# A change to a kernel

A Trainium2 kernel in Tile. Each change is traced through the code before it is run; then its result is given, and at the end why.

## The inputs

From the reference program:

~~~python
D_MODEL = 1024
BATCH = 1
SEQ = 2048
DEPTH = 2
PLE_DIM = 256
RET_HEADS = 4
RET_HEAD_DIM = 128
SB_HEADS = 4
SB_HEAD_DIM = 128
RET_WIDTH = RET_HEADS * RET_HEAD_DIM
SB_WIDTH = SB_HEADS * SB_HEAD_DIM
EVEN_WIDTH = RET_WIDTH + SB_WIDTH
EVEN_PROJ = 4 * RET_WIDTH + 4 * SB_WIDTH
RET_CHUNK = 128
SB_BLOCK = 128
ROPE_BASE = 10000.0
RWKV_HEAD_DIM = 64
RWKV_HEADS = D_MODEL // RWKV_HEAD_DIM
DECAY_LORA = 64
ICLR_LORA = 64
VRES_LORA = 32
N_EVEN = (DEPTH + 1) // 2
N_ODD = DEPTH // 2
N_VRES = max(N_ODD - 1, 0)
RMS_EPS = 1e-6
GN_EPS = 1e-5
LNX_EPS = 64e-5
kernel_name = "hybrid_retention_stickbreak_rwkv7_ple"
_drawn_inputs = setup_inputs
def setup_inputs(seed: int = 0) -> dict:
    key = jax.random.key(seed)
    ks = jax.random.split(key, 32)
    nrm = lambda kk, shape, s: jax.random.normal(kk, shape, jnp.float32) * s
    uni = lambda kk, shape: jax.random.uniform(kk, shape, jnp.float32)
    D = D_MODEL
    return {
        "x": nrm(ks[0], (BATCH, SEQ, D), 1.0),
        "p": nrm(ks[1], (DEPTH, BATCH, SEQ, PLE_DIM), 1.0),
        "norm_gain": 1.0 + nrm(ks[2], (DEPTH, D), 0.1),
        "final_gain": 1.0 + nrm(ks[3], (D,), 0.1),
        "ple_proj": nrm(ks[4], (DEPTH, PLE_DIM, D), PLE_DIM ** -0.5),
        "ple_gate": nrm(ks[5], (DEPTH, D, D), D ** -0.5),
        "even_w_in": nrm(ks[6], (N_EVEN, D, EVEN_PROJ), D ** -0.5),
        "even_w_out": nrm(ks[7], (N_EVEN, EVEN_WIDTH, D), EVEN_WIDTH ** -0.5),
        "ret_gn_gain": 1.0 + nrm(ks[8], (N_EVEN, RET_WIDTH), 0.1),
        "odd_mu": uni(ks[9], (N_ODD, 6, D)),
        "odd_w_in": nrm(ks[10], (N_ODD, 4, D, D), D ** -0.5),
        "odd_w_out": nrm(ks[11], (N_ODD, D, D), D ** -0.5),
        "rwkv_w0": -6.0 + 5.0 * uni(ks[12], (N_ODD, D)),
        "rwkv_w1": nrm(ks[13], (N_ODD, D, DECAY_LORA), D ** -0.5),
        "rwkv_w2": nrm(ks[14], (N_ODD, DECAY_LORA, D), 0.1 * DECAY_LORA ** -0.5),
        "rwkv_a0": nrm(ks[15], (N_ODD, D), 0.1),
        "rwkv_a1": nrm(ks[16], (N_ODD, D, ICLR_LORA), D ** -0.5),
        "rwkv_a2": nrm(ks[17], (N_ODD, ICLR_LORA, D), 0.1 * ICLR_LORA ** -0.5),
        "rwkv_v0": 1.0 + nrm(ks[18], (N_VRES, D), 0.1),
        "rwkv_v1": nrm(ks[19], (N_VRES, D, VRES_LORA), D ** -0.5),
        "rwkv_v2": nrm(ks[20], (N_VRES, VRES_LORA, D), 0.1 * VRES_LORA ** -0.5),
        "rwkv_k_k": 0.85 + nrm(ks[21], (N_ODD, D), 0.1),
        "rwkv_k_a": 1.0 + nrm(ks[22], (N_ODD, D), 0.1),
        "rwkv_r_k": nrm(ks[23], (N_ODD, RWKV_HEADS, RWKV_HEAD_DIM), 0.1),
        "rwkv_lnx_gain": 1.0 + nrm(ks[24], (N_ODD, D), 0.1),
        "rwkv_lnx_bias": nrm(ks[25], (N_ODD, D), 0.02),
    }
def setup_inputs(seed=0):
    import zlib
    import numpy as np
    out = dict(_drawn_inputs(seed))
    spreads = {}
    factors = {'rwkv_w1': 8.0,
     'rwkv_w2': 8.0,
     'rwkv_a0': 3.966,
     'rwkv_a1': 3.974,
     'rwkv_a2': 4.009,
     'rwkv_lnx_bias': 8.0}
    for name, (base, spread) in spreads.items():
        noise = np.random.default_rng([zlib.crc32(name.encode()), seed]).standard_normal(out[name].shape)
        drawn = base * np.exp(spread * noise) if base else spread * noise
        out[name] = __import__('jax').numpy.asarray(drawn.astype(out[name].dtype))
    for name, factor in factors.items():
        out[name] = (out[name] * factor).astype(out[name].dtype)
    return out
~~~

## The kernel

This version passes the check below. Parts that the changes do not touch are left out, as marked.

~~~python
import math
from contextlib import ExitStack
import numpy as np
import concourse.bass as bass
import concourse.tile as tile
from concourse import mybir
F32 = mybir.dt.float32
F32R = mybir.dt.float32r
AF = mybir.ActivationFunctionType
ALU = mybir.AluOpType
PSUM = bass.MemoryType.PSUM
DRAM = bass.MemoryType.DRAM
P = 128
D = 1024
S = 2048
NB = D // P
HT = 1024
NHALF = S // HT
TB = 512
NTB = HT // TB
NTT = HT // P
RH = 4
SH = 4
NH = 16
C = 64
# ... lines 26 to 45 left out
def constants():
    p = np.arange(P)
    c = np.zeros((P, C_N), np.float32)
    c[:, C_ID : C_ID + P] = np.eye(P)
    c[:, C_RET : C_RET + P] = p[:, None] <= p[None, :]
    c[:, C_SB : C_SB + P] = np.where(p[None, :] < p[:, None], 0.0, NEG)
    s, t = (p % C)[:, None], np.arange(C)[None, :]
    c[:, C_ST : C_ST + C] = s < t
    c[:, C_IN : C_IN + C] = s <= t
    c[:, C_OFF : C_OFF + C] = s // 32 < t // 32
    c[:, C_SEL] = p < 64
    c[:, C_SEL + 1] = p >= 64
    g = 1.0 - 2.0 ** (-5.0 - np.arange(RH))
    c[:, C_QS : C_QS + RH] = g[None, :] ** (p - (P - 1.0))[:, None]
    c[:, C_KS : C_KS + RH] = QK * g[None, :] ** (P - 1.0 - p)[:, None]
    c[:, C_SCAN : C_SCAN + TB] = (np.arange(TB) % C != 0)[None, :]
    inv = (10000.0 ** (-np.arange(64) / 64)).astype(np.float32)
    ang = (np.arange(S, dtype=np.float32)[:, None] * inv[None, :]).astype(np.float64)
# ... lines 64 to 71 stand in the diff
        for it in list(live):
            for _ in range(it[1]):
                try:
                    next(it[0])
                except StopIteration:
                    live.remove(it)
                    break
class Trunk:
    def __init__(self, ctx, tc, ins, out):
        self.ctx, self.tc, self.nc, self.i, self.out = ctx, tc, tc.nc, ins, out
        nc = self.nc
        pool = lambda name, bufs, **kw: ctx.enter_context(tc.tile_pool(name=name, bufs=bufs, **kw))
        self.cst = pool("cst", 1)
        self.dr = pool("dr", 1, space=DRAM)
        self.n = 0
        k = self.cst.tile([P, C_N], F32, name="k")
        nc.sync.dma_start(k, ins["c_mat"])
        self.k = k
        self.ident = k[:, C_ID : C_ID + P]
        self.identr = self.cst.tile([P, P], F32R, name="identr")
        nc.scalar.copy(self.identr, self.ident)
        self.sbmask = self.cst.tile([P, P], F32R, name="sbmask")
        nc.scalar.copy(self.sbmask, k[:, C_SB : C_SB + P])
        self.ones = self.cst.tile([P, 1], F32, name="ones")
        nc.gpsimd.memset(self.ones, 1.0)
# ... lines 97 to 99 left out
        self.ssacc = self.cst.tile([P, HT], F32, name="ssacc")
        self.gstate = self.cst.tile([P, RH, P], F32, name="gstate")
# ... lines 102 to 104 left out
        self.pc = self.cst.tile([P, NB, HT // C], F32, name="pc")
        self.dd = {}
    def open_dense(self, es):
        pool = lambda name, bufs: es.enter_context(self.tc.tile_pool(name=name, bufs=bufs))
        self.wraw, self.wp, self.act = pool("wraw", 2), pool("wp", 5), pool("act", 16)
    def u(self, s):
        self.n += 1
        return f"{s}_{self.n}"
    def load_vectors(self):
        nc, i = self.nc, self.i
        rows = [
# ... lines 116 to 126 left out
        with self.tc.tile_pool(name="vl", bufs=1) as vl, self.tc.tile_pool(name="vps", bufs=1, space=PSUM) as vps:
            t = vl.tile([n, P], F32, name="vrows")
            nc.gpsimd.memset(t, 0.0)
            for j, src in rows:
                nc.sync.dma_start(t[j * NB : (j + 1) * NB, :], src.rearrange("(b p) -> b p", p=P))
            nc.sync.dma_start(t[V_GN * NB : V_GN * NB + RH, :], i["ret_gn_gain"][0].rearrange("(b p) -> b p", p=P))
            ps = vps.tile([P, n], F32, name="vt")
            nc.tensor.transpose(ps, t, self.ident[:n, :n])
# ... lines 135 to 137 left out
        nc.vector.tensor_scalar(self.omu, v[:, V_MU * NB : (V_MU + 6) * NB], -1.0, 1.0, op0=ALU.mult, op1=ALU.add)
        self.oka = self.cst.tile([P, NB], F32, name="oka")
        nc.vector.tensor_scalar(self.oka, v[:, V_KA * NB : (V_KA + 1) * NB], -1.0, 1.0, op0=ALU.mult, op1=ALU.add)
    def col(self, which, b):
        return self.vec[:, which * NB + b : which * NB + b + 1]
    def split(self, src, hi, lo, lo_eng=None):
        nc = self.nc
        nc.scalar.copy(hi, src)
        (lo_eng or nc.vector).tensor_tensor(lo, src, hi.bitcast(F32), op=ALU.subtract)
    def weights(self, src, shape):
        nc = self.nc
        raw = self.wraw.tile(shape, F32, tag="wraw", name=self.u("wraw"))
        for dst, s in src(raw):
            nc.sync.dma_start(dst, s)
        hi = self.wp.tile(shape, F32R, tag="whi", name=self.u("whi"))
        lo = self.wp.tile(shape, F32R, tag="wlo", name=self.u("wlo"))
        self.split(raw, hi, lo, nc.gpsimd)
# ... lines 155 to 164 left out
    def mm3(self, ps, a, b, first, last):
        nc = self.nc
        nc.tensor.matmul(ps, a[0], b[0], start=first, stop=False)
        nc.tensor.matmul(ps, a[0], b[1], start=False, stop=False)
        nc.tensor.matmul(ps, a[1], b[0], start=False, stop=last)
    def proj_T(self, w, acts, evac, psp, nb=NB, m=P):
        pss = [psp.tile([P, TB], F32, tag="proj", name=self.u("pj")) for _ in range(NTB)]
# ... lines 172 to 187 left out
            pss = [psp.tile([P, TB], F32, tag="proj", name=self.u("pj")) for _ in range(2)]
# ... lines 189 to 210 left out
        nc.vector.tensor_scalar(v, src, scale, eps, op0=ALU.mult, op1=ALU.add)
# ... lines 212 to 218 left out
    def l0_norm(self, w):
# ... lines 220 to 222 left out
        with tc.tile_pool(name="n0", bufs=2) as sb, tc.tile_pool(name="n0p", bufs=2, space=PSUM) as psp:
            for tb in range(NTB):
                xs = []
                rbp = psp.tile([P, TB], F32, tag="rb", name=self.u("rbp"))
                for j in range(4):
# ... lines 228 to 231 left out
                    st = sb.tile([P, 1], F32, tag="st", name=self.u("st"), bufs=4)
# ... lines 233 to 255 left out
    def retention(self, w):
        nc, tc = self.nc, self.tc
        wi = self.i["even_w_in"][0]
        with ExitStack() as es:
            pool = lambda n, b, **kw: es.enter_context(tc.tile_pool(name=n, bufs=b, **kw))
            sb = pool("rt", 2)
            pj = pool("rtj", 4, space=PSUM)
            pq = pool("rtq", 2, space=PSUM)
            po = pool("rto", 2, space=PSUM)
            rope = sb.tile([P, NTT, 192], F32, name=self.u("rope"), tag="rope", bufs=1)
            nc.sync.dma_start(rope, self.i["c_rope"][w * HT : (w + 1) * HT, :].rearrange("(t p) c -> p t c", p=P))
            def load(h):
                res = []
                for b0 in range(0, NB, 2):
                    res.append(
# ... lines 271 to 284 left out
            def head(h, ws):
                on = sb.tile([P, NTT, P], F32, tag="on", name=self.u("on"))
                sg = sb.tile([P, NTT, P], F32, tag="sg", name=self.u("sg"))
                st = sb.tile([P, NTT, 6], F32, tag="bst", name=self.u("bst"))
                mv = sb.tile([P, NTT, 2], F32, tag="mv", name=self.u("mv"))
                gc = (1.0 - 2.0 ** (-5.0 - h)) ** P
                def tok(t, ps):
                    qk = sb.tile([P, 2, 2, 64], F32, tag="qk", name=self.u("qk"))
                    nc.scalar.activation(qk[:, 0], ps[:, 0:128], AF.Copy, scale=self.k[:, C_QS + h : C_QS + h + 1])
                    nc.scalar.activation(qk[:, 1], ps[:, 128:256], AF.Copy, scale=self.k[:, C_KS + h : C_KS + h + 1])
# ... lines 295 to 299 left out
                    cosb = rope[:, t, 0:64].unsqueeze(1).unsqueeze(1).to_broadcast([P, 2, 2, 64])
                    sinb = rope[:, t, 64:192].rearrange("p (h f) -> p h f", h=2).unsqueeze(1).to_broadcast([P, 2, 2, 64])
                    nc.vector.tensor_tensor(ra, qk, cosb, op=ALU.mult)
                    nc.gpsimd.tensor_tensor(rb, qk[:, :, ::-1, :], sinb, op=ALU.mult)
                    nc.vector.tensor_tensor(ra, ra, rb, op=ALU.add)
# ... lines 305 to 308 left out
                    tp = pq.tile([P, 4, P], F32, tag="tp", name=self.u("tp"))
                    nc.tensor.transpose(tp[:, 0], rf[:, 0:128], self.ident)
                    nc.tensor.transpose(tp[:, 1], rf[:, 128:256], self.ident)
                    qkT = sb.tile([P, 2, P], F32, tag="qkT", name=self.u("qkT"))
                    nc.scalar.copy(qkT, tp[:, 0:2])
                    yield
                    nc.tensor.matmul(tp[:, 2], qkT[:, 1], qkT[:, 0], start=True, stop=True)
                    sT = sb.tile([P, P], F32, tag="sT", name=self.u("sT"))
                    nc.vector.tensor_tensor(sT, tp[:, 2], self.k[:, C_RET : C_RET + P], op=ALU.mult)
                    yield
                    ob = po.tile([P, 2, P], F32, tag="ob", name=self.u("ob"))
# ... lines 320 to 322 left out
                    nc.vector.scalar_tensor_tensor(self.gstate[:, h], ob[:, 1], gc, tst, op0=ALU.mult, op1=ALU.add)
                    nc.vector.bn_stats(st[:, t], ob[:, 0])
                    nc.vector.bn_aggr(mv[:, t], st[:, t])
                    nc.scalar.copy(on[:, t], ob[:, 0])
                    yield
                queue = []
                for _ in self.proj_N(ws, self.hn, lambda t, ps: queue.append(tok(t, ps)), pj):
# ... lines 330 to 335 left out
                rs = self.rsqrt(sb, mv[:, :, 1], 1.0, GN_EPS, NTT, "rs")
                mx = self.dr.tile([P, HT], F32, name=self.u("mx"))
                self.mixed[h] = mx
                yield
                for q in range(2):
                    tp = pq.tile([P, 4, P], F32, tag="tp", name=self.u("tq"))
                    for j in range(4):
# ... lines 343 to 347 left out
                        nc.tensor.transpose(tp[:, j], on[:, t], self.ident)
                        yield
                    mo = sb.tile([P, TB], F32, tag="mo", name=self.u("mo"))
                    nc.scalar.activation(mo, tp.rearrange("p a b -> p (a b)"), AF.Copy, scale=self.col(V_GN, h))
                    nc.sync.dma_start(mx[:, q * TB : (q + 1) * TB], mo)
                    yield
            yield from chain(lambda h=h: head(h, load(h)) for h in range(RH))
    def stick(self, w):
        nc, tc, dd = self.nc, self.tc, self.dd
        wi = self.i["even_w_in"][0]
# ... lines 358 to 367 stand in the diff
                def evac(t, ps):
                    vt = sb.tile([P, 2, 512], F32R, tag="pst", name=self.u("vt"))
                    self.split(ps, vt[:, 0], vt[:, 1])
                    for j in range(2):
                        nc.sync.dma_start(dd["v", w][j, :, t], vt[:, j].bitcast(F32))
                yield from self.proj_N(ws, self.hn, evac, pj)
            def proj(h):
                for nm, c0 in (("k", 2560), ("q", 2048), ("g", 3584)):
                    wt = self.w_cols(wi, c0 + h * P)
                    dd[nm, h, w] = self.dr.tile([1 if nm == "g" else 2, P, HT], F32, name=self.u("d" + nm))
                    def evac(t, ps):
                        dst = dd[nm, h, w]
                        sl = slice(t * TB, (t + 1) * TB)
                        st = sb.tile([P, 2, TB], F32R, tag="pst", name=self.u("pst"))
                        hi, lo = st[:, 0], st[:, 1]
                        if nm == "k":
                            self.split(ps, hi, lo)
                        elif nm == "q":
                            nc.scalar.activation(hi, ps, AF.Copy, scale=QK)
                            nc.vector.scalar_tensor_tensor(
                                lo, ps, QK, hi.bitcast(F32), op0=ALU.mult, op1=ALU.subtract
                            )
                        else:
                            nc.scalar.copy(hi.bitcast(F32), ps)
# ... lines 392 to 497 stand in the diff
        with ExitStack() as es:
            pool = lambda n, b, **kw: es.enter_context(tc.tile_pool(name=n, bufs=b, **kw))
            hp = pool("tlh", 16)
            sb = pool("tl", 2)
            pj = pool("tlj", 4, space=PSUM)
            pp = pool("tlp", 2, space=PSUM)
            pt = pool("tlt", 2, space=PSUM)
            wt = self.w_cols(w_out, 0)
            mx = self.new_acts()
            for d in range(NB):
                for t in range(NTB):
                    sl = slice(t * TB, (t + 1) * TB)
                    m = sb.tile([P, TB], F32, tag="m", name=self.u("m"))
                    nc.sync.dma_start(m, mixed(d, sl))
                    if gates(d, sl) is not None:
# ... lines 513 to 516 left out
                    self.split(m, mx[d][0][:, sl], mx[d][1][:, sl], nc.gpsimd)
            hs = [tuple(hp.tile([P, HT], F32R, tag="hp", name=self.u("hp")) for _ in range(2)) for _ in range(NB)]
            for ob in range(NB):
                def evac(t, ps):
                    sl = slice(t * TB, (t + 1) * TB)
                    r = sb.tile([P, TB], F32, tag="r", name=self.u("r"))
                    nc.sync.dma_start(r, resid[ob][:, sl])
                    nc.vector.tensor_tensor(r, ps, r, op=ALU.add)
                    self.split(r, hs[ob][0][:, sl], hs[ob][1][:, sl], nc.gpsimd)
                nwt = self.w_cols(w_out, (ob + 1) * P) if ob + 1 < NB else None
                for _ in self.proj_T(wt, mx, evac, pj):
                    pass
                wt = nwt
            pT = self.new_acts(2)
            for q in range(NTB):
                tps = [pt.tile([P, 4, P], F32, tag="pt", name=self.u("pt")) for _ in range(2)]
                for j in range(4):
                    r0 = w * HT + (q * 4 + j) * P
                    pr = sb.tile([P, PLE], F32, tag="m", name=self.u("pr"))
                    nc.sync.dma_start(pr, i["p"][l, 0, r0 : r0 + P, :])
                    for d in range(2):
                        nc.tensor.transpose(tps[d][:, j], pr[:, d * P : (d + 1) * P], self.ident)
                sl = slice(q * TB, (q + 1) * TB)
                for d in range(2):
                    self.split(tps[d].rearrange("p a b -> p (a b)"), pT[d][0][:, sl], pT[d][1][:, sl])
            h1 = []
            for ob in range(NB):
                wg = self.w_cols(i["ple_gate"][l], ob * P)
                wq = self.w_cols(i["ple_proj"][l], ob * P, nb=2)
                if l == 0:
                    h1.append(self.dr.tile([P, HT], F32, name=self.u("h1")))
                else:
                    h1.append(self.act.tile([P, HT], F32, tag="act", name=self.u("h2")))
                def evac(t, ps):
                    sl = slice(t * TB, (t + 1) * TB)
                    g = sb.tile([P, TB], F32, tag="g", name=self.u("g"))
                    nc.scalar.activation(g, ps, AF.Sigmoid)
                    q = pp.tile([P, TB], F32, tag="pp", name=self.u("pp"))
                    for d in range(2):
                        self.mm3(
# ... lines 557 to 560 left out
                    nc.gpsimd.tensor_tensor(
                        o, hs[ob][0][:, sl].bitcast(F32), hs[ob][1][:, sl].bitcast(F32), op=ALU.add
                    )
                    nc.vector.tensor_tensor(o, o, g, op=ALU.add)
                    if ob == 0:
                        nc.scalar.activation(self.ssacc[:, sl], o, AF.Square)
                    else:
                        nc.scalar.activation(g, o, AF.Square)
                        nc.gpsimd.tensor_tensor(self.ssacc[:, sl], self.ssacc[:, sl], g, op=ALU.add)
                    if l == 0:
                        nc.sync.dma_start(h1[ob][:, sl], o)
                    else:
                        nc.scalar.activation(h1[ob][:, sl], o, AF.Copy, scale=self.col(V_GF, ob))
                for _ in self.proj_T(wg, hs, evac, pj):
                    pass
            if l == 0:
                return h1
            rs = self.token_rstd(sb, pt)
            for t in range(NTT):
                o = [sb.tile([P, TB], F32, tag="o", name=self.u("fo")) for _ in range(2)]
                for q in range(2):
                    tp = pt.tile([P, 4, P], F32, tag="pt", name=self.u("ft"))
                    for j in range(4):
                        nc.tensor.transpose(tp[:, j], h1[q * 4 + j][:, t * P : (t + 1) * P], self.ident)
# ... lines 585 to 591 left out
        ps = psp.tile([P, NTT], F32, tag="pt", name=self.u("ssp"))
# ... lines 593 to 595 left out
    def l1_proj(self, w, h1):
        nc, tc, i = self.nc, self.tc, self.i
        wi = i["odd_w_in"][0]
        dr = lambda shp, nm: self.dr.tile(shp, F32, name=self.u(nm))
# ... lines 600 to 606 left out
        with ExitStack() as es:
# ... lines 608 to 611 left out
            pj = pool("pjj", 4, space=PSUM)
# ... lines 613 to 617 left out
                rbp = pj.tile([P, TB], F32, tag="proj", name=self.u("rbp"))
# ... lines 619 to 641 left out
            def mix(p):
                xs = []
                for d in range(NB):
# ... lines 645 to 647 left out
                    for t in range(NTB):
                        a = sb.tile([P, TB], F32, tag="mxa", name=self.u("mxa"), bufs=2)
                        sl = slice(t * TB, (t + 1) * TB)
                        nc.scalar.activation(
# ... lines 652 to 654 left out
                            scale=self.omu[:, p * NB + d : p * NB + d + 1],
# ... lines 656 to 668 left out
            def run(p, evacs, xs):
                wt = self.w_cols(wi[p], 0)
                for ob in range(NB):
                    nwt = self.w_cols(wi[p], (ob + 1) * P) if ob + 1 < NB else None
                    yield from self.proj_T(wt, xs, evacs(ob), pj)
                    wt = nwt
# ... lines 675 to 677 left out
            ssp = pst.tile([P, NTT, NH], F32, tag="pt", name=self.u("ssk"))
# ... lines 679 to 707 left out
            pm = [pj.tile([P, TB], F32, tag="proj", name=self.u("pm")) for _ in range(NTB)]
# ... lines 709 to 747 left out
            bnp = pst.tile([P, NTT, 2, NB], F32, tag="pt", name=self.u("bnp"))
            def prep():
# ... lines 750 to 755 left out
                for ob in range(NB):
                    for t in range(NTB):
                        sl = slice(t * TB, (t + 1) * TB)
                        T = lambda tag, **kw: sb.tile([P, TB], F32, tag=tag, name=self.u(tag), **kw)
                        cs = lambda x: x.rearrange("p (c t) -> p c t", t=C)
# ... lines 761 to 786 left out
                        for j in range(4):
                            nc.tensor.matmul(
                                rnp[:, j * P : (j + 1) * P],
                                rnx[:, j].rearrange("p a b -> p (a b)"),
                                self.ident,
# ... lines 792 to 796 left out
                        nc.vector.tensor_tensor_scan(
                            L, self.k[:, C_SCAN : C_SCAN + TB], sg, 0.0, op0=ALU.mult, op1=ALU.add
# ... lines 799 to 801 left out
                        nc.scalar.activation(pw[:, :, 1 : C + 1], cs(L), AF.Exp, scale=-DEC)
                        nc.gpsimd.tensor_copy(self.pc[:, ob, t * NC : (t + 1) * NC], pw[:, :, C])
                        en = T("sg")
                        nc.scalar.activation(en, L, AF.Exp, scale=DEC)
                        yield
                        kp = T("kp")
                        nc.vector.tensor_scalar(
                            kp, a, self.col(V_KA, ob), self.oka[:, ob : ob + 1], op0=ALU.mult, op1=ALU.add
                        )
                        nc.gpsimd.tensor_tensor(kp, kp, k, op=ALU.mult)
                        nc.vector.scalar_tensor_tensor(k, k, self.col(V_KK, ob), rnp, op0=ALU.mult, op1=ALU.mult)
                        rk = T("L")
                        nc.vector.scalar_tensor_tensor(rk, kp, self.col(V_RK, ob), r, op0=ALU.mult, op1=ALU.mult)
# ... lines 815 to 825 left out
                        nc.vector.tensor_tensor(ar[:, :, 0], cs(k), pw[:, :, 0:C], op=ALU.mult)
                        nc.gpsimd.tensor_tensor(ar[:, :, 1], cs(r), pw[:, :, 1 : C + 1], op=ALU.mult)
                        nc.vector.tensor_tensor(a, a, k, op=ALU.mult)
                        for par in range(2):
                            hs = slice(64 * par, 64 * par + 64)
                            nc.vector.tensor_tensor(kb[hs, :, par], cs(a)[hs], cs(en)[hs], op=ALU.mult)
                            nc.gpsimd.tensor_tensor(kb[hs, :, 1 - par], cs(kp)[hs], cs(en)[hs], op=ALU.mult)
# ... lines 833 to 835 left out
            def dense():
                yield from v_proj()
                yield from g_proj()
            interleave((dense(), 2), (prep(), 1))
            bon = sb.tile([P, NTT, 2, NB], F32, tag="a", name=self.u("bon"))
            nc.scalar.copy(bon, bnp)
# ... lines 842 to 844 left out
    def recur(self, w, es, lean=False):
        nc, tc, i = self.nc, self.tc, self.i
        yT = self.dr.tile([P, NB, HT], F32, name=self.u("yT"))
        pool = lambda n, b, **kw: es.enter_context(tc.tile_pool(name=n, bufs=b, **kw))
        one = pool("rc1", 1)
        sb = pool("rc", 2)
        pg = pool("rcg", 1 if lean else 2, space=PSUM)
        pt = pool("rct", 1 if lean else 3, space=PSUM)
        px = pool("rcx", 1 if lean else 2, space=PSUM)
        py = pool("rcy", 1, space=PSUM)
        dr = pool("rcd", 2, space=DRAM)
        ahead = 3 if lean else 4
        m_st, m_off = self.k[:, C_ST : C_ST + P], self.k[:, C_OFF : C_OFF + C]
        half = lambda par: slice(64 * par, 64 * par + 64)
        NCH = HT // C
        st = [{} for _ in range(NCH)]
        T = lambda tag, shape, bufs: sb.tile(shape, F32, tag=tag, name=self.u(tag), bufs=bufs)
        lnx = []
        for nm in ("rwkv_lnx_gain", "rwkv_lnx_bias"):
            t = one.tile([P, NB, C], F32, name=self.u("lnx"))
            for par in range(2):
                src = i[nm][0].rearrange("(o s c) -> s o c", s=2, c=C)[par]
                nc.sync.dma_start(t[half(par)], src.unsqueeze(0).to_broadcast([C, NB, C]))
            lnx.append(t)
        bonus = one.tile([P, NCH, NB], F32, name=self.u("bon"))
        for par in range(2):
            nc.sync.dma_start(bonus[half(par)], self.d_b[par].rearrange("(c t) o -> t c o", t=C))
# ... lines 872 to 879 stand in the diff
            for par in range(2):
                nc.sync.dma_start(d["xr"][half(par), par], self.d_ar[half(par), :, s])
            d["kb"] = T("kb", [P, NB, 2, C], ahead - 1)
            nc.sync.dma_start(d["kb"], self.d_kb[:, :, s])
        def load_v(s):
            d = st[s]
            d["w"] = T("w", [P, 2, 2, NB, C], 2)
            for par in range(2):
# ... lines 888 to 890 left out
        def gram(s):
            d = st[s]
# ... lines 893 to 896 left out
            else:
                d["na"] = st[s - 1]["na"]
            na = d["na"]
            for g in range(2):
                obs = slice(4 * g, 4 * g + 4)
                for par in range(2):
# ... lines 903 to 908 left out
                    bc = lambda m: m.unsqueeze(1).to_broadcast([64, 4, m.shape[1]])
# ... lines 910 to 912 left out
                    nc.scalar.activation(na[br, obs, c], ps[br, :, 0:C], AF.Copy, scale=-1.0)
# ... lines 914 to 916 left out
            nc.gpsimd.tensor_tensor(
                d["aoff"], na[:, :, c], m_off.unsqueeze(1).to_broadcast([P, NB, C]), op=ALU.mult
            )
            yield
        def base(p):
            na = st[2 * p]["na"].rearrange("p o c t -> p (o c) t")
            nad = dr.tile([4, 16, 32, 32], F32, tag="nad", name=self.u("nad"))
            for b in range(4):
                o = (b % 2) * 32
                nc.sync.dma_start(nad[b].rearrange("u r t -> r u t"), na[b * 32 : (b + 1) * 32, :, o : o + 32])
# ... lines 927 to 941 stand in the diff
                            wb[:, j, m + 1 :], nb[:, m, m + 1 :], wb[:, j, m : m + 1], wb[:, j, m + 1 :],
                            op0=ALU.mult, op1=ALU.add,
                        )
                else:
                    nc.vector.tensor_tensor(
                        pr[:, :k, :n],
                        nb[:, m, m + 1 :].unsqueeze(1).to_broadcast([P, k, n]),
                        wb[:, :k, m : m + 1].to_broadcast([P, k, n]),
                        op=ALU.mult,
                    )
# ... lines 952 to 958 stand in the diff
                nc.sync.dma_start(by_q[q], wb[q::2])
            tdiag = tds[p % 2].rearrange("p o c t -> p (o c) t")
            for b in range(4):
                o = (b % 2) * 32
                nc.sync.dma_start(
                    tdiag[b * 32 : (b + 1) * 32, :, o : o + 32],
                    td[b * 16 : (b + 1) * 16].rearrange("u r t -> r u t"),
                )
            yield "scatter"
        def heads(ps, lhs, rhs):
# ... lines 969 to 973 left out
        def kbt(s):
            d = st[s]
            d["kbt"] = T("kbt", [P, NB, P], 2)
            for g in range(2):
                ps = pt.tile([P, 4, P], F32, tag="t", name=self.u("kt"))
                for j in range(4):
                    nc.tensor.transpose(ps[:, j], d["kb"][:, 4 * g + j].rearrange("p a b -> p (a b)"), self.ident)
                nc.scalar.copy(d["kbt"][:, 4 * g : 4 * g + 4], ps)
                yield
        def chunk(s):
            d = st[s]
# ... lines 985 to 994 left out
            nc.scalar.copy(xs, ps)
            yield
            ps = pt.tile([P, NB, C], F32, tag="t", name=self.u("f"))
            heads(ps, d["aoff"], t32)
            f = T("f", [P, NB, C], 1)
            nc.scalar.copy(f, ps)
            yield
            ps = pt.tile([P, NB, C], F32, tag="t", name=self.u("tt"))
            heads(ps, f, tdiag)
            tt = T("tt", [P, NB, C], 1)
            nc.vector.tensor_tensor(tt, ps, tdiag, op=ALU.add)
# ... lines 1006 to 1009 left out
            heads(ps, tt, xs)
            for par in range(2):
                nc.scalar.activation(uv[half(par), par], ps[half(par)], AF.Copy, scale=-1.0)
# ... lines 1013 to 1021 left out
            for par in range(2):
                hs = half(par)
                nx = self.sstate if s == NCH - 1 else st[s + 1]["w"][:, 0, par]
                nc.vector.tensor_tensor(tmp[hs], ps[hs], sv[hs, par], op=ALU.add)
                (nc.gpsimd if par else nc.vector).tensor_tensor(
                    nx[hs], tmp[hs], self.pc[hs, :, s].unsqueeze(2).to_broadcast([64, NB, C]), op=ALU.mult
# ... lines 1028 to 1038 left out
            nc.scalar.copy(y, ps)
            vt = d["vt"] = T("vt", [P, NB, C], 2)
            for par in range(2):
                nc.sync.dma_start(
                    vt[half(par)].rearrange("t o f -> t (o f)"), self.d_v[par, s * C : (s + 1) * C, :]
                )
            yield
        def post(s):
            d = st[s]
            y, vt = d["y"], d["vt"]
            bc = lambda x: x.unsqueeze(2).to_broadcast([P, NB, C])
            mean, var = T("mean", [P, NB], 2), T("var", [P, NB], 2)
            sq = T("sq", [P, NB, C], 1)
            nc.vector.tensor_reduce(mean, y, axis=mybir.AxisListType.X, op=ALU.add)
# ... lines 1053 to 1056 left out
            nc.vector.tensor_reduce(var, sq, axis=mybir.AxisListType.X, op=ALU.add)
# ... lines 1058 to 1060 left out
            nc.gpsimd.tensor_tensor(vt, vt, bc(bonus[:, s]), op=ALU.mult)
            nc.gpsimd.tensor_tensor(y, y, lnx[0], op=ALU.mult)
            nc.vector.tensor_tensor(vt, vt, lnx[1], op=ALU.add)
            yield
            nc.vector.tensor_tensor(y, y, vt, op=ALU.add)
            yield
            ps = pt.tile([P, 4, P], F32, tag="t", name=self.u("yt"))
            for j in range(4):
                nc.tensor.transpose(ps[:, j], y[:, 2 * j : 2 * j + 2].rearrange("p a b -> p (a b)"), self.ident)
            if s % 2 == 0:
                d["yo"] = T("yo", [P, 4, 2, 2, C], 1)
            else:
                d["yo"] = st[s - 1]["yo"]
            nc.scalar.copy(d["yo"][:, :, :, s % 2], ps.rearrange("p a (s t) -> p a s t", s=2))
            if s % 2:
                ts = slice((s - 1) * C, (s + 1) * C)
                for o2 in range(2):
                    for par in range(2):
                        nc.sync.dma_start(
                            yT[half(par), o2::2, ts],
# ... lines 1081 to 1083 left out
        def main():
            load_v(0)
            w0 = st[0]["w"]
# ... lines 1087 to 1090 left out
            for s in range(3):
                yield from gram(s)
# ... lines 1093 to 1095 left out
                if s == 0:
                    yield from kbt(s)
            yield from b
            b, ps_ = None, None
            for s in range(NCH):
# ... lines 1101 to 1119 left out
                yield from go("qbggbpqbgbqbpgbqgbkbpkqbpbqbpb")
                for n in "gkpq":
                    if n in gens:
                        for _ in gens[n]:
                            yield
                if s % 2 == 0:
                    b = base(s // 2 + 1) if s + 2 < NCH else None
                    if b:
                        yield next(b)
                elif "b" in gens:
                    for _ in gens["b"]:
                        yield
                    b = None
# ... lines 1133 to 1146 stand in the diff
                    lambda d, sl: self.mixed[d][:, sl],
# ... lines 1148 to 1160 stand in the diff
        try:
            next(queue[0])
        except StopIteration:
            queue.pop(0)
def pipeline(gens, n, depth):
    live = []
    for g in gens:
        for _ in range(n):
            next(g)
            yield
        live.append(g)
        if len(live) > depth:
            for _ in live.pop(0):
                yield
    for g in live:
        for _ in g:
            yield
# ... lines 1178 to 1196 left out
    "odd_mu", "odd_w_in", "odd_w_out", "rwkv_w0", "rwkv_w1", "rwkv_w2", "rwkv_a0", "rwkv_a1", "rwkv_a2",
    "rwkv_k_k", "rwkv_k_a", "rwkv_r_k", "rwkv_lnx_gain", "rwkv_lnx_bias",
]
def build(tc, ins, out):
    with ExitStack() as ctx:
        Trunk(ctx, tc, ins, out).run()
def kernel(**inputs):
    import concourse.bacc as bacc
    from concourse.bass_utils import run_bass_kernel_spmd
# ... lines 1206 to 1212 stand in the diff
        ins[name] = nc.dram_tensor(f"in_{name}", a.shape, mybir.dt.from_np(a.dtype), kind="ExternalInput").ap()
    out = nc.dram_tensor("out_0", (1, S, D), F32, kind="ExternalOutput").ap()
    with tile.TileContext(nc) as tc:
        build(tc, ins, out)
    r = run_bass_kernel_spmd(nc, [arrays], core_ids=[0])
    return r.results[0]["out_0"]
~~~

## The check

Each version is built for the chip and then run in the instruction-level simulator with its race detector on. The run must end, and the outputs must be finite and agree with the reference within bounds. A version can fail by a data race, a semaphore race, a deadlock, NaN or inf, wrong values, a read of memory that it has not written, or a refusal by the build. The simulator fills memory that was never written with NaN and refuses most reads of bytes that still belong to an earlier tile. Tile gives a tile its slot at its first write; tiles of one tag take their slots in the order in which the code first writes them, while other ready work may be reordered; a deadlock over slots is found when the kernel is built.

## Change 1, to the kernel above

~~~diff
--- before.py
+++ after.py
@@ -64,8 +64,7 @@
     rope = np.concatenate([np.cos(ang), -np.sin(ang), np.sin(ang)], 1).astype(np.float32)
     row = 2 * np.arange(16)[None, :, None] + (p % 2)[:, None, None]
     col = np.arange(32)[None, None, :]
-    m32 = np.stack([row < col, row == col], 1).astype(np.float32)
-    return c, rope, m32
+    return c, rope, (row == col).astype(np.float32)
 def interleave(*gens):
     live = [[g, n] for g, n in gens]
     while live:
@@ -358,10 +357,7 @@
         with ExitStack() as es:
             pool = lambda n, b, **kw: es.enter_context(tc.tile_pool(name=n, bufs=b, **kw))
             sb = pool("sk", 2)
-            pj = pool("skj", 2, space=PSUM)
-            pz = pool("skz", 2, space=PSUM)
-            pt = pool("skt", 2, space=PSUM)
-            po = pool("sko", 2, space=PSUM)
+            pj = pool("skj", 4 if w else 2, space=PSUM)
             def vproj():
                 ws = [self.w_rows(wi, b0, 3072) for b0 in range(0, NB, 2)]
                 dd["v", w] = self.dr.tile([2, P, NTT, 512], F32, name=self.u("dv"))
@@ -392,106 +388,118 @@
                         for j in range(dst.shape[0]):
                             nc.sync.dma_start(dst[j, :, sl], st[:, j].bitcast(F32))
                     yield from self.proj_T(wt, self.hn, evac, pj)
-            def attn(h):
-                mx = self.dr.tile([P, HT], F32, name=self.u("mx"))
-                self.mixed[RH + h] = mx
-                kv = {}
-                for g in (0, 1) if w == 0 else (2, 1, 0, 3):
-                    g0 = (g % 2) * 512
-                    kt = sb.tile([P, 2, 512], F32R, tag="kg", name=self.u("kg"), bufs=4)
-                    nc.gpsimd.dma_start(kt, dd["k", h, g // 2][:, :, g0 : g0 + 512].rearrange("j p t -> p j t"))
-                    vt = sb.tile([P, 2, 4, P], F32R, tag="vg", name=self.u("vg"), bufs=4)
-                    for j in range(2):
-                        nc.gpsimd.dma_start(
-                            vt[:, j], dd["v", g // 2][j, :, (g % 2) * 4 : (g % 2) * 4 + 4, h * P : (h + 1) * P]
-                        )
-                    kv[g] = (kt, vt)
-                def unit(qp, g, st):
-                    i0 = w * NTT + qp * 2
-                    carry = st["carry"]
-                    kt, vt = kv[g]
-                    ts = slice(qp * 256, (qp + 1) * 256)
-                    if "q" not in st:
-                        st["q"] = sb.tile([P, 2, 256], F32R, tag="q", name=self.u("q"))
-                        nc.gpsimd.dma_start(st["q"], dd["q", h, w][:, :, ts].rearrange("j p t -> p j t"))
-                    q = st["q"]
-                    nk = [min(4, i0 + qi - 4 * g + 1) for qi in range(2)]
-                    wt = []
-                    for qi in range(2):
-                        kw = nk[qi] * P
-                        qc = slice(qi * P, (qi + 1) * P)
-                        z = pz.tile([P, 512], F32, tag="z", name=self.u("z"))
-                        nc.tensor.matmul(z[:, :kw], q[:, 0, qc], kt[:, 0, :kw], start=True, stop=False)
-                        nc.tensor.matmul(z[:, :kw], q[:, 0, qc], kt[:, 1, :kw], start=False, stop=False)
-                        if i0 + qi - 4 * g < 4:
-                            nc.tensor.matmul(z[:, kw - P : kw], self.identr, self.sbmask, start=False, stop=False)
-                        nc.tensor.matmul(z[:, :kw], q[:, 1, qc], kt[:, 0, :kw], start=False, stop=True)
-                        z = z[:, :kw]
-                        be = sb.tile([P, 512], F32, tag="be", name=self.u("be"), bufs=4)[:, :kw]
-                        om = sb.tile([P, 512], F32, tag="om", name=self.u("om"), bufs=2)[:, :kw]
-                        rr = sb.tile([P, 513], F32, tag="rr", name=self.u("rr"), bufs=3)
-                        nc.scalar.activation(om, z, AF.Sigmoid, scale=-1.0)
-                        nc.scalar.activation(be, z, AF.Sigmoid)
-                        if carry[qi] is None:
-                            nc.gpsimd.memset(rr[:, kw : kw + 1], 1.0)
-                        else:
-                            nc.gpsimd.tensor_copy(rr[:, kw : kw + 1], carry[qi])
-                        nc.vector.tensor_tensor_scan(
-                            rr[:, 0:kw][:, ::-1],
-                            om[:, ::-1],
-                            self.ones.to_broadcast([P, kw]),
-                            rr[:, kw : kw + 1],
-                            op0=ALU.mult,
-                            op1=ALU.mult,
-                        )
-                        carry[qi] = rr[:, 0:1]
-                        nc.gpsimd.tensor_tensor(be, be, rr[:, 1 : kw + 1], op=ALU.mult)
-                        c = be
-                        wt.append(c)
-                        yield
-                    wT = [sb.tile([P, 4, 256], F32R, tag=f"wT{j}", name=self.u("wT")) for j in range(2)]
-                    for qi in range(2):
-                        n = nk[qi]
-                        tp = pt.tile([P, 4, P], F32, tag="tp", name=self.u("tp"))
-                        for j in range(n):
-                            nc.tensor.transpose(tp[:, j], wt[qi][:, j * P : (j + 1) * P], self.ident)
-                        cs = slice(qi * P, (qi + 1) * P)
-                        self.split(tp[:, :n], wT[0][:, :n, cs], wT[1][:, :n, cs])
-                        yield
-                    if "ot" not in st:
-                        st["ot"] = po.tile([P, 256], F32, tag="ot", name=self.u("ot"))
-                    ot = st["ot"]
-                    last = nk[1] - 1
-                    for j in range(nk[1]):
-                        cs = slice(0 if j < nk[0] else P, 256)
-                        self.mm3(
-                            ot[:, cs],
-                            (vt[:, 0, j], vt[:, 1, j]),
-                            (wT[0][:, j, cs], wT[1][:, j, cs]),
-                            g == (i0 + 1) // 4 and j == 0,
-                            g == 0 and j == last,
-                        )
-                    if g == 0:
-                        mo = sb.tile([P, 256], F32, tag="mo", name=self.u("mo"))
-                        nc.scalar.copy(mo, ot)
-                        nc.sync.dma_start(mx[:, ts], mo)
-                    yield
-                units = []
-                for qp in range(4):
-                    st = {"carry": [None, None]}
-                    units += [unit(qp, g, st) for g in range((w * NTT + qp * 2 + 1) // 4, -1, -1)]
-                yield from pipeline(units, 2, 1)
             for _ in vproj():
                 pass
             for _ in proj(0):
                 pass
-            for h in range(SH):
-                a = attn(h)
+            if w:
+                for h in range(1, SH):
+                    for _ in proj(h):
+                        pass
+                return
+            for h, a in enumerate(self.attention(w, es)):
                 if h + 1 < SH:
-                    interleave((a, 1 if w == 0 else 3), (proj(h + 1), 1))
+                    interleave((a, 1), (proj(h + 1), 1))
                 else:
                     for _ in a:
                         pass
+    def attention(self, w, es, lean=False):
+        nc, tc, dd = self.nc, self.tc, self.dd
+        pool = lambda n, b, **kw: es.enter_context(tc.tile_pool(name=n, bufs=b, **kw))
+        sb = pool("at", 2)
+        pz = pool("atz", 2, space=PSUM)
+        pt = pool("att", 1 if lean else 2, space=PSUM)
+        po = pool("ato", 1 if lean else 2, space=PSUM)
+        def attn(h):
+            mx = self.dr.tile([P, HT], F32, name=self.u("mx"))
+            self.mixed[RH + h] = mx
+            kv = {}
+            for g in (0, 1) if w == 0 else (2, 1, 0, 3):
+                g0 = (g % 2) * 512
+                kt = sb.tile([P, 2, 512], F32R, tag="kg", name=self.u("kg"), bufs=4)
+                nc.gpsimd.dma_start(kt, dd["k", h, g // 2][:, :, g0 : g0 + 512].rearrange("j p t -> p j t"))
+                vt = sb.tile([P, 2, 4, P], F32R, tag="vg", name=self.u("vg"), bufs=4)
+                for j in range(2):
+                    nc.gpsimd.dma_start(
+                        vt[:, j], dd["v", g // 2][j, :, (g % 2) * 4 : (g % 2) * 4 + 4, h * P : (h + 1) * P]
+                    )
+                kv[g] = (kt, vt)
+            def unit(qp, g, st):
+                i0 = w * NTT + qp * 2
+                carry = st["carry"]
+                kt, vt = kv[g]
+                ts = slice(qp * 256, (qp + 1) * 256)
+                if "q" not in st:
+                    st["q"] = sb.tile([P, 2, 256], F32R, tag="q", name=self.u("q"))
+                    nc.gpsimd.dma_start(st["q"], dd["q", h, w][:, :, ts].rearrange("j p t -> p j t"))
+                q = st["q"]
+                nk = [min(4, i0 + qi - 4 * g + 1) for qi in range(2)]
+                wt = []
+                for qi in range(2):
+                    kw = nk[qi] * P
+                    qc = slice(qi * P, (qi + 1) * P)
+                    z = pz.tile([P, 512], F32, tag="z", name=self.u("z"))
+                    nc.tensor.matmul(z[:, :kw], q[:, 0, qc], kt[:, 0, :kw], start=True, stop=False)
+                    nc.tensor.matmul(z[:, :kw], q[:, 0, qc], kt[:, 1, :kw], start=False, stop=False)
+                    if i0 + qi - 4 * g < 4:
+                        nc.tensor.matmul(z[:, kw - P : kw], self.identr, self.sbmask, start=False, stop=False)
+                    nc.tensor.matmul(z[:, :kw], q[:, 1, qc], kt[:, 0, :kw], start=False, stop=True)
+                    z = z[:, :kw]
+                    be = sb.tile([P, 512], F32, tag="be", name=self.u("be"), bufs=3 if lean else 4)[:, :kw]
+                    om = sb.tile([P, 512], F32, tag="om", name=self.u("om"), bufs=2)[:, :kw]
+                    rr = sb.tile([P, 513], F32, tag="rr", name=self.u("rr"), bufs=2 if lean else 3)
+                    nc.scalar.activation(om, z, AF.Sigmoid, scale=-1.0)
+                    nc.scalar.activation(be, z, AF.Sigmoid)
+                    if carry[qi] is None:
+                        nc.gpsimd.memset(rr[:, kw : kw + 1], 1.0)
+                    else:
+                        nc.gpsimd.tensor_copy(rr[:, kw : kw + 1], carry[qi])
+                    nc.vector.tensor_tensor_scan(
+                        rr[:, 0:kw][:, ::-1],
+                        om[:, ::-1],
+                        self.ones.to_broadcast([P, kw]),
+                        rr[:, kw : kw + 1],
+                        op0=ALU.mult,
+                        op1=ALU.mult,
+                    )
+                    carry[qi] = rr[:, 0:1]
+                    nc.gpsimd.tensor_tensor(be, be, rr[:, 1 : kw + 1], op=ALU.mult)
+                    c = be
+                    wt.append(c)
+                    yield
+                wT = [sb.tile([P, 4, 256], F32R, tag=f"wT{j}", name=self.u("wT"), bufs=1 if lean else 2) for j in range(2)]
+                for qi in range(2):
+                    n = nk[qi]
+                    tp = pt.tile([P, 4, P], F32, tag="tp", name=self.u("tp"))
+                    for j in range(n):
+                        nc.tensor.transpose(tp[:, j], wt[qi][:, j * P : (j + 1) * P], self.ident)
+                    cs = slice(qi * P, (qi + 1) * P)
+                    self.split(tp[:, :n], wT[0][:, :n, cs], wT[1][:, :n, cs])
+                    yield
+                if "ot" not in st:
+                    st["ot"] = po.tile([P, 256], F32, tag="ot", name=self.u("ot"))
+                ot = st["ot"]
+                last = nk[1] - 1
+                for j in range(nk[1]):
+                    cs = slice(0 if j < nk[0] else P, 256)
+                    self.mm3(
+                        ot[:, cs],
+                        (vt[:, 0, j], vt[:, 1, j]),
+                        (wT[0][:, j, cs], wT[1][:, j, cs]),
+                        g == (i0 + 1) // 4 and j == 0,
+                        g == 0 and j == last,
+                    )
+                if g == 0:
+                    mo = sb.tile([P, 256], F32, tag="mo", name=self.u("mo"))
+                    nc.scalar.copy(mo, ot)
+                    nc.sync.dma_start(mx[:, ts], mo)
+                yield
+            units = []
+            for qp in range(4):
+                st = {"carry": [None, None]}
+                units += [unit(qp, g, st) for g in range((w * NTT + qp * 2 + 1) // 4, -1, -1)]
+            yield from pipeline(units, 2, 1)
+        return [attn(h) for h in range(SH)]
     def tail(self, l, w, mixed, gates, resid):
         nc, tc, i = self.nc, self.tc, self.i
         w_out = i["even_w_out"][0] if l == 0 else i["odd_w_out"][0]
@@ -872,8 +880,8 @@
         tds = [one.tile([P, NB, 2, C], F32, name=self.u("tds")) for _ in range(2)]
         for t in tds:
             nc.gpsimd.memset(t, 0.0)
-        m32 = one.tile([P, 2, 16, 32], F32, name=self.u("m32"))
-        nc.sync.dma_start(m32, i["c_m32"])
+        eye = one.tile([P, 16, 32], F32, name=self.u("eye"))
+        nc.sync.dma_start(eye, i["c_eye"])
         def load(s):
             d = st[s]
             d["xr"] = T("xr", [P, 2, NB, 2, C], ahead + 1)
@@ -927,15 +935,13 @@
             nb = T("nb", [P, 32, 32], 1)
             flat = nad.rearrange("b u r t -> (b u) (r t)")
             wb = T("wb", [P, 16, 32], 1)
-            rows = nad.rearrange("b u (j q) t -> q (b u) j t", q=2)
+            nc.gpsimd.tensor_copy(wb, eye)
             for q in range(2):
                 nc.sync.dma_start(nb[q::2].rearrange("u r t -> u (r t)"), flat)
-                nc.sync.dma_start(wb[q::2], rows[q])
             yield "gather"
             pr = T("prd", [P, 16, 32], 1)
-            nc.vector.tensor_tensor(wb, wb, m32[:, 0], op=ALU.mult)
-            for m in range(1, 31):
-                n, k = 31 - m, (m + 1) // 2
+            for m in range(31):
+                n, k = 31 - m, m // 2 + 1
                 if k <= 2:
                     for j in range(k):
                         nc.vector.scalar_tensor_tensor(
@@ -952,7 +958,6 @@
                     nc.vector.tensor_tensor(wb[:, :k, m + 1 :], wb[:, :k, m + 1 :], pr[:, :k, :n], op=ALU.add)
                 if m % 2 == 0:
                     yield
-            nc.vector.tensor_tensor(wb, wb, m32[:, 1], op=ALU.add)
             td = dr.tile([64, 32, 32], F32, tag="td", name=self.u("td"))
             by_q = td.rearrange("u (j q) t -> q u j t", q=2)
             for q in range(2):
@@ -1133,14 +1138,26 @@
             yield from post(NCH - 1)
         return main(), yT
     def run(self):
+        self.dd = {}
+        rec = {}
         for w in range(NHALF):
             with ExitStack() as es:
                 self.open_dense(es)
-                self.mixed, self.dd = {}, getattr(self, "dd", {})
+                self.mixed = {}
                 self.l0_norm(w)
                 for _ in self.retention(w):
                     pass
                 self.stick(w)
+            if w:
+                with ExitStack() as es:
+                    r, rec[w - 1] = self.recur(w - 1, es, lean=True)
+                    heads = self.attention(w, es, lean=True)
+                    def attn():
+                        for a in heads:
+                            yield from a
+                    interleave((attn(), 1), (r, 3))
+            with ExitStack() as es:
+                self.open_dense(es)
                 h1 = self.tail(
                     0,
                     w,
@@ -1148,13 +1165,15 @@
                     lambda d, sl: None if d < RH else self.dd["g", d - RH, w][0, :, sl],
                     self.xT,
                 )
-                dg = self.l1_proj(w, h1)
-            with ExitStack() as es:
-                rec, yT = self.recur(w, es)
-                for _ in rec:
-                    pass
-            with ExitStack() as es:
-                self.open_dense(es)
+                self.later = getattr(self, "later", []) + [(h1, self.l1_proj(w, h1))]
+        with ExitStack() as es:
+            r, rec[NHALF - 1] = self.recur(NHALF - 1, es)
+            for _ in r:
+                pass
+        with ExitStack() as es:
+            self.open_dense(es)
+            for w, (h1, dg) in enumerate(self.later):
+                yT = rec[w]
                 self.tail(1, w, lambda d, sl: yT[:, d, sl], lambda d, sl: dg[d][:, sl], h1)
 def step(queue):
     if queue:
@@ -1206,7 +1225,7 @@
     nc = bacc.Bacc("TRN2", target_bir_lowering=False, num_devices=1)
     arrays, ins = {}, {}
     given = {n: inputs[n] for n in _INS}
-    given["c_mat"], given["c_rope"], given["c_m32"] = constants()
+    given["c_mat"], given["c_rope"], given["c_eye"] = constants()
     for name, a in given.items():
         a = np.ascontiguousarray(a)
         arrays[f"in_{name}"] = a
~~~

### Trace

1. Hunks in order.
 - `constants()`: returns a diagonal `row == col` (shape 128 x 16 x 32) in place of the two-plane `m32`.
 - `stick`: PSUM pools reduced to `skj` (4 bufs if w, else 2). `attn` moves out. For w=1 all heads are projected and it returns.
 - `attention(w, es, lean)`: pools `at`, `atz` 2, `att` 1 or 2, `ato` 1 or 2. Lean bufs: `be` 3, `rr` 2, `wT0`/`wT1` 1.
 - `recur`: `eye` tile replaces `m32`.
 - `base`: `wb` starts from `eye`, m runs 0..30, k = m//2+1, final add removed.
 - `run`: `recur(0, lean=True)` interleaves with `attention(1, lean=True)`. Tails of layer 1 move to the end.
 - `kernel`: input name `c_eye`.

2. `base` algebra. Are the rows complete at each m? Partition q holds rows 2j+q. Old code started from the masked matrix and updated rows below m, with k = (m+1)//2. New code starts from the identity, so row m has a 1 at column m when step m adds `nb[:, m, m+1:]` times it. At m=0, k=1, n=31: row 0 gains its own entries; row 1 has `wb[1,0]` = 0 and gains nothing. At m=2, k=2 covers rows 0..3, row 3 being zero at column 2. At m=30, k=16, n=1. The temporary `pr` is [16, 32], so k=16 fits. The removed rows load and mask are replaced by these products, and the diagonal is already present. Values agree.

3. Who writes `wb` and `eye`? `c_eye` is 128 x 16 x 32 fp32, matching the `eye` tile. The DMA fills it before `nc.gpsimd.tensor_copy(wb, eye)`, an SBUF to SBUF copy legal on GpSimd. Tile orders both.

4. PSUM banks. For w=0 in `stick`: 2 + 2 + 2 + 2 = 8. For w=1: 4. In the joint phase: recur lean is 1+1+1+1 = 4 and attention is 2+1+1 = 4, total 8. That is exactly the 8 banks the Trainium skill gives in "PSUM — Partial Sum Buffer".

5. Cross-half state. Could `recur(0)` read data of half 1? It runs after `stick(1)` and before `l1_proj(1)`, so `self.pc` and the `self.d_*` buffers still come from `l1_proj(0)`. `self.dd` is made once, so `dd["k", h, 0]` survives. `self.mixed` is reset before `retention(1)` and filled by `attention(1)` before `tail(0, 1, ...)`. `later` keeps `h1` (DRAM) and `dg`; the body that creates `dg` is partly left out.

6. Lean `wT` with one slot. Unit u's `wT` is first written after its two `rr` phases. Under `pipeline(units, 2, 1)` unit 0 finishes wholly before unit 1's third step. Its last readers are the `mm3` calls of unit 0, which need nothing from unit 1's `wT`. The slot frees.

7. Lean `be` with three slots. Traced order: u0.q0, u0.q1, u1.q0, u1.q1. The fourth wants the slot of u0.q0, whose last readers, the transposes in u0, are written later in the code. Does this close a cycle? Those transposes need only `be` of u0, a `tp` slot and the identity. None of them depends on the fourth `be`, so as ready work they may be ordered ahead of it. No cycle by this tag.

8. Lean `rr` with two slots. The lines are:
 - `rr = sb.tile([P, 513], ..., bufs=2 if lean else 3)`
 - `nc.gpsimd.tensor_copy(rr[:, kw : kw + 1], carry[qi])`
 - `carry[qi] = rr[:, 0:1]`

 With a carry the copy is the new tile's first write, and it reads the tile of the previous unit with the same qi. Take w=1, qp=0: i0 = 8, and g starts at (8+0+1)//4 = 2, so the units are g = 2, 1, 0 sharing one `st`.
 - Unit g=2, qi=0: nk = min(4, 8-8+1) = 1, kw = 128, carry None, memset of `rr` A, slot 0.
 - Unit g=2, qi=1: nk = 2, kw = 256, carry None, memset of `rr` B, slot 1.
 - Unit g=1, qi=0: nk = 4, kw = 512, carry[0] = A[:, 0:1]. The copy's first write to `rr` C needs a slot.

9. Can a slot be free at C? A is still to be read by this very copy, so A cannot be released before the copy has run, and the copy cannot run before C has a slot. B is held by carry[1], read in unit g=1, qi=1 by the copy that first writes D. Tiles of a tag are first written in code order, so D comes after C. B therefore waits on D, D on C, and C on A or B. No reordering of other work breaks this: the edges are the copy's own read and the tag's order.

10. Does the three-slot form differ on the same trips? A, B, C occupy slots 0, 1, 2. C's copy then ends A's carry read; after A's multiply into `be` too, slot 0 goes to D, whose copy then releases B. At unit g=0 a third slot is again free. The w=0 path calls `attention(w, es)` without lean and keeps three. Only the joint phase of half 1 has two, and every qp there has at least three g values (qp=3: i0 = 14, g starts at 3), so a carried unit is unavoidable.

11. Space in the joint phase. Attention lean: `kg` 16 KiB, `vg` 16, `q` 4, `be` 6, `om` 4, `rr` about 4, `wT` 8, `mo` 2, about 60 KiB. Recur shows `xr` 4 x 8 = 32, `kb` 8, `w` 16, `tds` 8, `kbt` 8, `nb` 4, and others. Several of its tiles sit in lines left out, so the total cannot be formed. A refusal for space is possible but not shown.

12. Weighing. The mask rewrite, the bank count and the half-to-half state close. The `rr` tag with two slots makes the carry copy wait for the tile that it itself reads, on every schedule. The forecast is a slot deadlock, found while the kernel is built. The unformed space total is the only rival.

Verdict before the run: it deadlocks (chance of passing: 3 in 100).

### Result

The version deadlocked.

~~~text
DeadlockException: Deadlock detected!
Tile vg_3155_16487 (needed by I-16488, InstDMACopy from kernel.py::423) is waiting for a slot of tag 'vg' of pool 'at' (bufs=4); all of that tag's slots are held by vg_2700_13792, vg_2702_13797, vg_2704_13802, vg_2706_13807.
Tile kg_3154_16485 (needed by I-16486, InstDMACopy from kernel.py::420) is waiting for a slot of tag 'kg' of pool 'at' (bufs=4); all of that tag's slots are held by kg_2699_13790, kg_2701_13795, kg_2703_13800, kg_2705_13805.
Tile rr_2735_13909 (needed by I-13912, InstTensorCopy from kernel.py::456) is waiting for a slot of tag 'rr' of pool 'at' (bufs=2); all of that tag's slots are held by rr_2711_13819, rr_2727_13880.
Tile om_2765_14046 (needed by I-14048, InstActivation from kernel.py::451) is waiting for a slot of tag 'om' of pool 'at' (bufs=2); all of that tag's slots are held by om_2734_13908, om_2742_13943.
Tile z_2782_14180 (needed by I-14181, InstMatmult from kernel.py::442) is waiting for a slot of tag 'z' of pool 'atz' (bufs=2); all of that tag's slots are held by z_2763_14041, z_2767_14065.
Tile q_3000_15548 (needed by I-15549, InstDMACopy from kernel.py::434) is waiting for a slot of tag 'q' of pool 'at' (bufs=2); all of that tag's slots are held by q_2781_14178, q_2878_14793.
Tile whi_4110_21526 (needed by I-21528, InstTensorCopy from kernel.py::144) is waiting for a slot of tag 'whi' of pool 'wp' (bufs=5); all of that tag's slots are held by whi_4023_21128, whi_4082_21262, whi_4089_21328, whi_4096_21394, whi_4103_21460.
Tile wraw_4123_21656 (needed by I-21657, InstDMACopy from kernel.py::150) is waiting for a slot of tag 'wraw' of pool 'wraw' (bufs=2); all of that tag's slots are held by wraw_4109_21524, wraw_4116_21590.
If the tiles on a line above must be live at the same time, raise bufs= for their tag or give some of them another tag.
  line 1234, in kernel: with tile.TileContext(nc) as tc:
~~~

## Trying a fix

Steps 8 and 9 found it: rr_2711 and rr_2727 are A and B of the two-slot tag, and rr_2735 is C, whose tensor_copy must read A. The om and z lines queue behind it. Copying each carry into a small tile frees A without a third wide slot.

~~~diff
--- before.py
+++ after.py
@@ -463,5 +463,7 @@
                         op1=ALU.mult,
                     )
-                    carry[qi] = rr[:, 0:1]
+                    cr = sb.tile([P, 1], F32, tag="cr", name=self.u("cr"), bufs=4)
+                    nc.gpsimd.tensor_copy(cr, rr[:, 0:1])
+                    carry[qi] = cr
                     nc.gpsimd.tensor_tensor(be, be, rr[:, 1 : kw + 1], op=ALU.mult)
                     c = be
~~~

Every reader of an rr tile now belongs to its own phase, so A is free before C is written. At most two carries are awaited, and cr has four slots. The values are unchanged. The new tag costs about 128 bytes per partition, where a third rr slot would cost about 2 KiB. The remaining risks are the space total of the joint phase, which left-out lines hide, and a fault elsewhere behind the deadlock. Chance of passing: 83 in 100.

The patched version passed the check.

The run confirms that two `rr` slots suffice once each carry is copied into `cr`, and that the joint phase fits the space; the patched version was not run on a chip. The patch cures the fault for the check and keeps the lean slot count. It adds one small GpSimd copy for each query block in every unit, on the half-0 path as well. No other printed place needs mending.

## Why change 1 failed

A tile gets its slot at its first write, and tiles of one tag are first written in code order; both come from the check's statement. A carry held in the tag that it feeds must therefore leave a slot for the tile whose first write reads it. Before the change `rr` had three slots, enough for two carries plus one new tile.

On a chip. The build stops while the instructions are being ordered, so no program exists and nothing reaches a chip.

The trace in hindsight. The forecast of a deadlock was right, and steps 8 and 9 decided it.

Step 11 left the space total open because of left-out lines. The patched version, with two `rr` slots and four of `cr`, settles that it fits the check's build. Its pass also bears out, for the check, the `eye` rewrite of step 2, the half-0 state of step 5, which relied on a partly left-out body for `dg`, and the lean `wT` and `be` counts of steps 6 and 7.

To carry over. When a change lowers `bufs` on a tag whose tiles carry a value into the next tile, count the carries alive at once plus the new tile whose first write reads one of them. Here two query blocks carry, so two slots cannot suffice while the carries stay in that tag.
